# A change to a kernel

A Trainium2 kernel in raw Bass. Each change is traced through the code before it is run; then its result is given, and at the end why.

## The inputs

From the reference program:

~~~python
D_MODEL = 1024
BATCH = 1
SEQ = 1024
DEPTH = 2
DEC_BATCH = 1
DEC_SEQ = 32
PAST_LEN = 512
CHUNK = 64
QBLOCK = 128
HEAD_DIM = 64
ROPE_THETA = 10000.0
EPS = 1e-6
NEG = -1e30
A_HEADS = 4
A_KV_HEADS = 2
A_GROUP = A_HEADS // A_KV_HEADS
WINDOW = 128
B_HEADS = 4
B_SUB = HEAD_DIM // 2
C_HEADS = 4
C_NOPE = 64
C_ROPE = 32
C_QK = C_NOPE + C_ROPE
C_V = 64
C_Q_RANK = 256
C_KV_RANK = 128
M_HEADS = 4
N_MEM = 256
D_FF = 2816
CONV_W = 3
MIX_WIDTH = A_HEADS * HEAD_DIM + B_HEADS * HEAD_DIM + C_HEADS * C_V + M_HEADS * HEAD_DIM
IN_SIZES = (A_HEADS * HEAD_DIM, A_KV_HEADS * HEAD_DIM, A_KV_HEADS * HEAD_DIM,
            2 * B_HEADS * B_SUB, 2 * B_HEADS * B_SUB, B_HEADS * HEAD_DIM,
            C_Q_RANK, C_KV_RANK, C_ROPE, M_HEADS * HEAD_DIM)
IN_COLS = sum(IN_SIZES)
kernel_name = "hybrid_stream_encoder_step"
~~~

The reference program's inputs, by name, type and shape:

~~~text
x_prompt: float32 [1, 1024, 1024]
x_sample: float32 [1, 32, 1024]
cache_a_k: float32 [2, 1, 128, 2, 64]
cache_a_v: float32 [2, 1, 128, 2, 64]
cache_b_k: float32 [2, 1, 512, 8, 32]
cache_b_v: float32 [2, 1, 512, 4, 64]
cache_c_kv: float32 [2, 1, 512, 128]
cache_c_pe: float32 [2, 1, 512, 32]
cache_mem_k: float32 [2, 1, 256, 4, 64]
cache_mem_v: float32 [2, 1, 256, 4, 64]
state_conv: float32 [2, 1, 2, 5632]
mem_prompt: float32 [1, 256, 1024]
norm1_g: float32 [2, 1024]
w_in: float32 [2, 1024, 1952]
a_qn_g: float32 [2, 64]
a_kn_g: float32 [2, 64]
a_sinks: float32 [2, 4]
b_qn_g: float32 [2, 32]
b_kn_g: float32 [2, 32]
b_lambda: float32 [2, 4, 32]
b_subln_g: float32 [2, 64]
c_cq_g: float32 [2, 256]
c_ckv_g: float32 [2, 128]
c_wuq: float32 [2, 256, 384]
c_wukv: float32 [2, 128, 512]
c_qn_g: float32 [2, 96]
c_kn_g: float32 [2, 96]
m_norm_g: float32 [2, 1024]
m_wkv: float32 [2, 1024, 512]
m_qn_g: float32 [2, 64]
m_kn_g: float32 [2, 64]
w_o: float32 [2, 1024, 1024]
norm2_g: float32 [2, 1024]
f_win: float32 [2, 1024, 5632]
f_conv_w: float32 [2, 3, 5632]
f_conv_b: float32 [2, 5632]
f_wout: float32 [2, 2816, 1024]
~~~

## The kernel

This version passes the check below. Parts that the changes do not touch are left out, as marked.

~~~python
import concourse.bass as bass
from concourse import mybir
F32 = mybir.dt.float32
F32R = mybir.dt.float32r
ALU = mybir.AluOpType
ACT = mybir.ActivationFunctionType
AX = mybir.AxisListType
P = 128
DEPTH, D, SEQ, DEC, PAST = 2, 1024, 1024, 32, 512
KC = D // P
T = SEQ + DEC
PT_TILES = SEQ // P
TILES = PT_TILES + 1
BANDS, BAND = 3, T // 3
DFF = 2816
FC = DFF // P
FG = FC // 2
NEG = -1e30
EPS = 1e-6
HD = 64
NMEM = 256
ROPE_COLS = 144
COL = dict(aq=0, akv=256, bq=512, bk=768, bv=1024, cq=1280, ckv=1536, mq=1696)
PW = 256
def build_program(nc, I, O, consts):
    nc_alloc = nc.alloc_sbuf_tensor_at
    base0 = 16512
    R_C = base0
    R_H = R_C + 11520
    R_X = R_H + 2 * KC * T * 4
    R_Q = R_X + KC * T * 4
    R_V = R_Q + KC * T * 4
    R_W = R_V + 13 * 256 * 4
    R_END = 229344
    names = [0]
    class Region:
        def __init__(self, start, end):
            self.at, self.end = start, end
        def take(self, name, shape, dtype=F32):
            n = 4
            for s in shape[1:]:
                n *= s
            names[0] += 1
            t = nc_alloc(f"{name}_{names[0]}", list(shape), dtype, offset=self.at)
            self.at += (n + 31) // 32 * 32
            assert self.at <= self.end, (name, self.at - self.end)
            return t
    class Regions:
        def __init__(self, *regions):
            self.regions = regions
        def take(self, name, shape, dtype=F32):
            n = 4
            for s in shape[1:]:
                n *= s
            for r in self.regions:
                if r.at + (n + 31) // 32 * 32 <= r.end:
                    return r.take(name, shape, dtype)
            raise AssertionError(name)
    rc = Region(R_C, R_H)
    ident = rc.take("ident", [P, P])
    mean_w = rc.take("mean_w", [P, P])
    head_mean_w = rc.take("head_mean_w", [P, P])
    rope = rc.take("rope", [P, TILES, ROPE_COLS])
    cols = rc.take("cols", [P, 3, P])
    eps_c = rc.take("eps_c", [P, 1])
    lam_c = rc.take("lam_c", [P, 2])
    neglam = rc.take("neglam", [P, 1])
    subln_c = rc.take("subln_c", [P, 1])
    sink = rc.take("sink", [P, 4])
# ... lines 70 to 75 stand in the diff
    x_t = Region(R_X, R_Q).take("x_t", [P, KC, T])
    k_st = Region(R_X, R_Q).take("k_st", [P, 8, SEQ], F32R)
    c_q_t = Region(R_X, R_Q).take("c_q_t", [P, 2, T])
    mk_hi = Region(R_X, R_Q).take("mk_hi", [P, 2, 2 * NMEM], F32R)
    mk_lo = Region(R_X + 16 * NMEM, R_Q).take("mk_lo", [P, 2, 2 * NMEM], F32R)
# ... lines 81 to 83 left out
    q2_hi = Region(R_Q, R_V).take("q2_hi", [P, 2, T], F32R)
    q2_lo = Region(R_Q + 8 * T, R_V).take("q2_lo", [P, 2, T], F32R)
    v_big = Region(R_V, R_W).take("v_big", [P, 13, 256])
    sumsq = Region(R_V, R_W).take("sumsq", [P, T])
    R_VAM = R_W + 47104
    R_GAIN = R_VAM + 5120
    v_am = Region(R_VAM, R_GAIN).take("v_am", [P, 10 * 128])
    v_a = v_am[:, :].rearrange("p (t c) -> p t c", c=128)
    v_m = v_am[:, 0:1024].rearrange("p (t c) -> p t c", c=256)
    ckv_t = Region(R_W, R_END).take("ckv_t", [P, T])
    R_W2 = R_W + 5120
    kb_s = Region(R_W + 24576, R_END).take("kb_s", [P, 8, PAST + DEC], F32R)
    kc_s = Region(R_W2, R_END).take("kc_s", [P, 8, PAST + DEC], F32R)
    ps = nc.alloc_psum_tensor("ps", [P, 8, 512], F32)
    x_spill = nc.dram_tensor("x_spill", [P, KC * T], F32, kind="Internal").ap()
# ... lines 99 to 101 left out
    def sem(name):
        all_sems.append(nc.alloc_semaphore(name))
        return all_sems[-1]
    class S:
# ... lines 106 to 116 left out
        hi_done = sem("hi_done")
        lo_done = sem("lo_done")
        z_done = sem("z_done")
# ... lines 120 to 122 left out
        rt_done = sem("rt_done")
# ... lines 124 to 134 left out
        v_out = sem("v_out")
# ... lines 136 to 140 left out
        den_ready = sem("den_ready")
        pre_rotated = sem("pre_rotated")
# ... lines 143 to 152 stand in the diff
        mem_loaded = sem("mem_loaded")
        x_spilled = sem("x_spilled")
        cols_turned = sem("cols_turned")
        cols_copied = sem("cols_copied")
        mem_squared = sem("mem_squared")
        mem_root = sem("mem_root")
        mem_scaled = sem("mem_scaled")
        mem_turned = sem("mem_turned")
        mem_copied = sem("mem_copied")
# ... lines 162 to 186 left out
    def chain(eng, sem):
        count = [0]
        def link(ins):
            count[0] += 1
            ins.then_inc(sem, 1)
            eng.wait_ge(sem, count[0])
        return link
    def tile_rows(t):
        return P if t < PT_TILES else DEC
# ... lines 196 to 248 left out
    def add_squares(dve, sq, k=None):
        for k in range(KC) if k is None else [k]:
            dve.wait_ge(S.sq_done, k + 1)
            if k == 0:
                dve.tensor_copy(sumsq[:, :], sq[:, 0, :]).then_inc(S.x_sq, 1)
# ... lines 254 to 311 stand in the diff
            self.lprod = w.take("lprod", [P, 2, 32])
            self.lsum = w.take("lsum", [P, 2])
            self.lexp = w.take("lexp", [P, 2])
            self.mem = w.take("mem", [P, 2, D])
            self.mem_sq = w.take("mem_sq", [P, D])
# ... lines 317 to 324 stand in the diff
            sp.dma_start(rows[2 * c2:2 * c2 + 8, 0, :], I["norm1_g"][layer].rearrange("(c p) -> c p", p=P)).then_inc(S.par_loaded, 16)
            sp.dma_start(rows[0:c2, 0, :], cw[0]).then_inc(S.par_loaded, 16)
# ... lines 327 to 333 stand in the diff
            st = I["state_conv"][layer, 0].rearrange("j (c p) -> j c p", p=P)
            c2 = 2 * FC
            for dst, src in [
# ... lines 337 to 340 left out
                (sink[:, :], I["a_sinks"][layer].partition_broadcast(P)),
                (lam_c[:, :], consts["lam"][layer].partition_broadcast(P)),
# ... lines 343 to 418 stand in the diff
        p["computed"] = p["cached"] is None and p["raw"] is None
        p["nblk"] = {None: 0, "plain": n_el // P, "raw": 1, "hhll": p["H"], "hlhl": p["H"], "after": n_el // P,
                     "after96": p["H"]}[p["stack"]]
        p["bw"] = 96 if p["stack"] == "after96" else P
        return Piece(p)
    class Piece:
        def __init__(self, p):
            self.product, self.zw, self.w_col, self.over_w = p["product"], p["zw"], p["w_col"], p["over_w"]
            self.copies, self.zsw, self.H, self.hd = p["copies"], p["zsw"], p["H"], p["hd"]
            self.rope_half, self.rope_first, self.rope_extra = p["rope_half"], p["rope_first"], p["rope_extra"]
            self.gain, self.cached, self.raw, self.stack, self.to = p["gain"], p["cached"], p["raw"], p["stack"], p["to"]
            self.res_out, self.v_out, self.placed = p["res_out"], p["v_out"], p["placed"]
# ... lines 431 to 436 stand in the diff
        @property
# ... lines 438 to 443 left out
        def __init__(self, **parts):
            self.sync, self.tensor, self.scalar = parts["sync"], parts["tensor"], parts["scalar"]
            self.vector, self.gpsimd, self.hooks = parts["vector"], parts["gpsimd"], parts["hooks"]
    def pieces_stage(layer, pieces, start, loads=(), late_loads=(), norm=None, order=None, over_results=None, results_size=0,
                     joint=None, work=None, gains=None):
        w = Region(start, R_END)
        w_hi = w.take("w_hi", [P, KC, PW], F32R)
        w_lo = w.take("w_lo", [P, KC, PW], F32R)
        w_raw = Region(start + KC * PW * 4, R_END).take("w_raw", [P, KC, PW])
        w = work or w
        stage = w.take("stage", [P, 4, 2, PW])
        z_bank = joint["z_bank"] if joint else 0
# ... lines 456 to 463 left out
        zs = w.take("zs", [P, 2, z_n])
# ... lines 465 to 472 left out
        ss = w.take("ss", [P, 2, h_n])
        rt = w.take("rt", [P, 2, h_n])
# ... lines 475 to 480 left out
        G = order or [(p, s) for p in pieces for s in range(len(p.steps))]
# ... lines 482 to 500 left out
        first_of, last_of = {}, {}
# ... lines 502 to 504 left out
        w_pieces = [p for p in pieces if p.w_col is not None]
# ... lines 506 to 516 left out
        n_scaled, scaled = {}, 0
# ... lines 518 to 521 left out
        w_sem = (S.w_loaded0, S.w_loaded1, S.w_loaded2, S.w_loaded3)
# ... lines 523 to 572 left out
        def first_low(dve, kk):
            dve.wait_ge(S.hi_done, kk + 1)
            dve.tensor_tensor(w_lo[:, 2 * kk:2 * kk + 2, :], w_raw[:, 2 * kk:2 * kk + 2, :],
                              w_hi[:, 2 * kk:2 * kk + 2, :].bitcast(F32), ALU.subtract).then_inc(S.lo_done, 1)
        if True:
            def sync(sp):
                def load_weights(p):
                    n = w_pieces.index(p)
                    wv = I["w_in"][layer].rearrange("(k p) n -> p k n", p=P)[:, :, p.w_col:p.w_col + PW]
                    for kk in range(4):
                        if n:
# ... lines 584 to 597 stand in the diff
                    if p in w_pieces and s == 0:
                        n = w_pieces.index(p)
                        if n + 1 < len(w_pieces):
                            load_weights(w_pieces[n + 1])
                        elif late_loads:
                            sp.wait_ge(S.lo_done, 4 * len(w_pieces))
                            for to, src in late_loads:
                                sp.dma_start(to, src).then_inc(S.data_loaded0, 16)
                    if p.v_out:
# ... lines 607 to 609 left out
                        for to, src in outs:
                            sp.dma_start(to, src).then_inc(S.v_out, 16)
                            n_v += 16
                    if results_out(g):
# ... lines 614 to 621 stand in the diff
                    if sent(n):
# ... lines 623 to 627 left out
            if True:
                def multiply(pe, g):
# ... lines 630 to 642 left out
                    if p.placed:
                        q, qs = p.placed(s)
                        pe.wait_ge(S.tr_copied, tr_n[at[id(q), qs] + 1])
                    for j in range(nt):
                        c = (t0 + j) * P
                        out = ps[0:r, z_bank + z % 2, j * p.zw:(j + 1) * p.zw]
                        if p.w_col is None:
                            last = p.product(pe, t0 + j, r, out)
                        else:
# ... lines 652 to 663 stand in the diff
                    t0, nt, r = p.steps[s]
# ... lines 665 to 671 left out
                    for n, (j, b, m) in enumerate(turned(g)):
# ... lines 673 to 675 left out
                        for i in range(m):
# ... lines 677 to 689 left out
                            last = pe.transpose(ps[0:p.bw, 4 + x % 4, i * P:i * P + r], src, ident[0:r, 0:r])
# ... lines 691 to 706 stand in the diff
            def scalar(act):
                def split(p):
                    n = w_pieces.index(p)
                    for kk in range(4):
# ... lines 711 to 718 stand in the diff
                    if not p.computed:
# ... lines 720 to 722 left out
                    act.wait_ge(S.z_done, z_i[g] + 1)
                    if p.normed and n >= 2:
                        act.wait_ge(S.res_done, n - 1)
                    if p.v_out is None and p.cached is None and s == 0 and p.w_col is None:
                        act.wait_ge(S.loads_done, n_loads)
                        if late_loads and g > first_of[id(w_pieces[-1])]:
# ... lines 729 to 736 stand in the diff
                    if not p.normed:
# ... lines 738 to 743 left out
                    act.activation(sq[0:r, 0:nt * p.n_el].rearrange("p (t c) -> p t c", c=p.n_el),
                                   zv[:, :, 0:p.n_el], ACT.Square).then_inc(S.sq_done, 1)
                def root(g):
                    p, s = G[g]
                    if not p.normed:
                        return
# ... lines 750 to 763 stand in the diff
                    for n, (j, b, m) in enumerate(turned(g)):
# ... lines 765 to 786 left out
                def high(g):
                    p, s = G[g]
                    if not p.splits:
                        return
                    if p.cached is None:
                        act.wait_ge(S.res_done, n_i[g] + 1)
                    elif s == 0 and late_loads:
                        act.wait_ge(S.data_loaded0, 16 * len(late_loads))
                    src, hi, lo = split_views(g)
                    act.copy(hi, src).then_inc(S.act_hi, 1)
# ... lines 797 to 802 stand in the diff
                        high(g)
# ... lines 804 to 811 left out
                place(NG - 1)
# ... lines 813 to 826 stand in the diff
                    if p.scale is not None:
                        n = p.bw if p.late_gain else P
                        dve.tensor_scalar(p.gain_t[0:n, :], p.gain_t[0:n, :], p.scale, None, ALU.mult).then_inc(S.gain_scaled, 1)
                        dve.wait_ge(S.gain_scaled, n_scaled[id(p)])
# ... lines 831 to 867 left out
                def results(g):
# ... lines 869 to 901 left out
                    else:
                        ins = dve.tensor_tensor(rg, ug, gb, ALU.mult)
# ... lines 904 to 908 left out
                def low(g):
                    p, s = G[g]
                    if not p.splits:
                        return
                    dve.wait_ge(S.act_hi, f_i[g] + 1)
                    if p.normed:
                        dve.wait_ge(S.res_done, n_i[g] + 1)
                    elif s == 0 and late_loads:
                        dve.wait_ge(S.data_loaded0, 16 * len(late_loads))
                    src, hi, lo = split_views(g)
                    dve.tensor_tensor(lo, src, hi.bitcast(F32), ALU.subtract).then_inc(S.fin_done, 1)
                def low_turned(g):
# ... lines 921 to 928 left out
                    else:
                        dve.tensor_tensor(lo, src, hi.bitcast(F32), ALU.subtract).then_inc(S.tr_low, 1)
# ... lines 931 to 936 stand in the diff
                        low_turned(g - 1)
# ... lines 938 to 945 stand in the diff
                    p, s = G[g]
# ... lines 947 to 977 left out
    PAIRS = [(2 * i, 2, P) for i in range(4)] + [(PT_TILES, 1, DEC)]
# ... lines 979 to 981 left out
    def frames(p_out, s_out, layer, pat="h d"):
# ... lines 983 to 1290 left out
            def sync_end(sp):
                for q in range(4):
                    sp.wait_ge(o_sem[q], sent[q])
# ... lines 1294 to 1340 left out
    FOUR_HEADS = joint_of(TILES, 2, [16 * 2 * len(range(q, TILES, 4)) for q in range(4)])
# ... lines 1342 to 1379 left out
    def group_m(layer):
        norm = FirstNorm(layer)
        def mem_product(pe, t, r, out):
# ... lines 1383 to 1398 stand in the diff
            loads=[(w_mem[:, :, :], I["m_wkv"][layer].rearrange("(k p) n -> p k n", p=P)),
                   (v_m[:, 2:4, :], I["cache_mem_v"][layer, 0].rearrange("(t p) h d -> p t (h d)", p=P))],
            late_loads=[(kc[:, :, :], I["cache_mem_k"][layer, 0].rearrange("(t p) h d -> p t (h d)", p=P))],
            norm=norm))
# ... lines 1403 to 1407 left out
    def pieces_b(layer):
        vo = frames(O["p_b_v"], O["s_b_v"], layer)
        ko = frames(O["p_b_k"], O["s_b_k"], layer)
        kc = Region(R_W + 16384, R_END).take("kc", [P, 4, 256])
# ... lines 1412 to 1418 stand in the diff
        bk = piece(PAIRS, w_col=COL["bk"], copies=zs_copy, zsw=256, H=8, hd=32, rope_half=16, gain=I["b_kn_g"][layer],
                   stack="hhll", to=lambda t: (k_st, 0, t * P) if t < PT_TILES else (kb_s, 0, PAST),
                   res_out=lambda t0, nt, r, rv: [(ko(t0, nt), rv)])
# ... lines 1422 to 1426 left out
        return pieces_stage(layer, [bq, bk, bv, cached], R_W, order=order + [(bv, 4)], over_results=kb_s, results_size=17408,
                     joint=FOUR_HEADS, gains=Region(R_GAIN, R_END),
                     loads=[(v_big[:, 8:12, :], I["cache_b_v"][layer, 0].rearrange("(t p) h d -> p t (h d)", p=P))],
                     late_loads=[(kc[:, :, :], I["cache_b_k"][layer, 0].rearrange("(t p) h d -> p t (h d)", p=P))])
# ... lines 1431 to 1435 left out
    def pieces_a(layer):
        room = Regions(Region(R_W, R_W + 16384), Region(R_W + 20992, R_W + 24064), Region(R_W + 40960, R_VAM))
        kc = Region(R_W + 24064, R_W + 24576).take("kc", [P, P])
        def v_tiles(t0, nt):
            a = t0 if t0 < PT_TILES else 9
            return slice(a, a + nt)
# ... lines 1442 to 1459 left out
        return pieces_stage(layer, [
# ... lines 1461 to 1467 stand in the diff
                  stack="after", to=lambda t: (ak_hi, ak_lo, SEQ)),
# ... lines 1469 to 1474 left out
    def pieces_c(layer):
# ... lines 1476 to 1489 left out
        cq = piece(PAIRS, w_col=COL["cq"], copies=zs_copy, zsw=256, H=1, hd=256, gain=I["c_cq_g"][layer],
                   stack="plain", to=lambda t: (c_q_t, 0, t * P))
        q_up = piece(SINGLES, product=q_product, placed=lambda s: (cq, s // 2), zw=384, zsw=384, copies=zs_copy, H=4, hd=96,
# ... lines 1493 to 1499 stand in the diff
        def keys(steps, latents, shared, v_tile, placed, to):
            def product(pe, t, r, out):
                return pe.matmul(out, latents(t, r), w_ukv[:, :], start=True, stop=True)
            def copies(t0, nt, r, bank, zs):
                b4 = bank.rearrange("p t (h c) -> p (t h) c", c=128)
                z4 = zs.rearrange("p t (h c) -> p (t h) c", c=96)
                return [(z4[:, :, 0:64], b4[:, :, 0:64]),
                        (v_big[0:r, v_tile(t0), :].rearrange("p (h c) -> p h c", c=64), b4[:, :, 64:128])]
# ... lines 1508 to 1524 left out
        return pieces_stage(layer, pieces, R_W2, order=order, joint=FOUR_HEADS,
            loads=[(w_uq[:, :, :], I["c_wuq"][layer].rearrange("(k p) n -> p k n", p=P))],
            late_loads=[(w_ukv[:, :], I["c_wukv"][layer]),
                        (lat_in[:, :, :], I["cache_c_kv"][layer, 0].rearrange("(t p) c -> p t c", p=P)),
                        (cpe_s[:, :, :], I["cache_c_pe"][layer, 0].rearrange("(t p) c -> p t c", p=P))])
# ... lines 1530 to 1548 left out
        stage = w.take("stage", [P, 2, KC, P])
        w_hi = w.take("w_hi", [P, 3, KC, P], F32R)
        w_lo = w.take("w_lo", [P, 3, KC, P], F32R)
# ... lines 1552 to 1554 left out
        by_token = [4, 5, 2, 3]
        units = [(k, part) for k in by_token for part in range(3)]
        w_sem = (S.w_loaded0, S.w_loaded1)
# ... lines 1558 to 1596 left out
                def high(i):
                    act.wait_ge(f_sem[i], 16)
                    act.copy(h_hi[:, by_feature[i], :], o_in[:, i, :]).then_inc(S.hi_done, 1)
# ... lines 1600 to 1635 left out
                def low(i):
                    k = by_feature[i]
                    dve.wait_ge(S.hi_done, i + 1)
                    dve.tensor_tensor(h_lo[:, k, :], o_in[:, i, :], h_hi[:, k, :].bitcast(F32), ALU.subtract).then_inc(S.lo_done, 1)
# ... lines 1640 to 1741 left out
        stage = w.take("stage", [P, 2, 1024])
        w_hi = w.take("w_hi", [P, 3, 1024], F32R)
        w_lo = w.take("w_lo", [P, 3, 1024], F32R)
# ... lines 1745 to 1751 left out
        rinv = w.take("rinv", [P, T])
        gain0 = 2 * 2 * FC + 8
        mean_banks = (6, 7, 6)
        w_sem = (S.w_loaded0, S.w_loaded1)
# ... lines 1756 to 1864 left out
                def mean(b):
                    pe.matmul(ps[:, mean_banks[b], 0:BAND], mean_w[:, :], sumsq[:, b * BAND:(b + 1) * BAND],
                              start=True, stop=True).then_inc(S.norm_mean, 1)
# ... lines 1868 to 1937 left out
                def high(i, par, j):
                    q = j // 2
                    act.wait_ge(S.prod_done, 2 * i + q + 1)
                    if not (isinstance(i, int) and i < 2):
                        act.wait_ge(S.down_done, 8 * (i - 1))
                    act.copy(act_hi[:, par, q, :], prod[:, :]).then_inc(S.act_hi, 1)
# ... lines 1944 to 2020 left out
                def low(i, par, j):
                    q = j // 2
                    dve.wait_ge(S.act_hi, 2 * i + q + 1)
                    dve.tensor_tensor(act_lo[:, par, q, :], prod[:, :], act_hi[:, par, q, :].bitcast(F32), ALU.subtract).then_inc(S.act_lo, 1)
# ... lines 2025 to 2145 left out
def kernel(**inputs):
# ... lines 2147 to 2152 left out
    for name in _INS:
        a = _np.ascontiguousarray(inputs[name])
        arrays[f"in_{name}"] = a
        ins[name] = nc.dram_tensor(f"in_{name}", a.shape, _mybir.dt.from_np(a.dtype), kind="ExternalInput").ap()
# ... lines 2157 to 2164 left out
~~~

## The check

Each version is built for the chip and then run in the instruction-level simulator with its race detector on. The run must end, and the outputs must be finite and agree with the reference within bounds. A version can fail by a data race, a semaphore race, a deadlock, NaN or inf, wrong values, a read of memory that it has not written, or a refusal by the build. The simulator fills memory that was never written with NaN and refuses most reads of bytes that still belong to an earlier tile.

## Change 1, to the kernel above

~~~diff
--- before.py
+++ after.py
@@ -70,6 +70,8 @@
     negsink = rc.take("negsink", [P, 4])
     cpe_all = rc.take("cpe_all", [P, TILES, 32])
     conv_st = rc.take("conv_st", [P, 2, 2, 2 * FC])
+    e_tok = rc.take("e_tok", [P, TILES])
+    r_tok = rc.take("r_tok", [P, TILES])
     rh = Region(R_H, R_X)
     h_hi = rh.take("h_hi", [P, KC, T], F32R)
     h_lo = rh.take("h_lo", [P, KC, T], F32R)
@@ -143,10 +145,11 @@
         norm_mean = sem("norm_mean")
         norm_root = sem("norm_root")
         norm_inv = sem("norm_inv")
-        norm_h = sem("norm_h")
+        norm_eps = sem("norm_eps")
+        mem_eps = sem("mem_eps")
+        mem_inv = sem("mem_inv")
         norm_hi = sem("norm_hi")
         norm_lo = sem("norm_lo")
-        norm_lo_pool = sem("norm_lo_pool")
         norm_step = sem("norm_step")
         par_loaded = sem("par_loaded")
         rest_loaded = sem("rest_loaded")
@@ -254,58 +257,12 @@
             else:
                 dve.wait_ge(S.x_sq, k)
                 dve.tensor_tensor(sumsq[:, :], sumsq[:, :], sq[:, k % 2, :], ALU.add).then_inc(S.x_sq, 1)
-    POOL_LO = (1, 3, 5)
-    class Norm:
-        def __init__(self, col0, banks, w):
-            self.col0, self.banks = col0, banks
-            self.root = w.take("root", [P, T])
-            self.rinv = w.take("rinv", [P, T])
-            self.h = w.take("h", [P, 2, T])
-        def mean(self, pe):
-            for b in range(BANDS):
-                pe.matmul(ps[:, self.banks[b], 0:BAND], mean_w[:, :], sumsq[:, b * BAND:(b + 1) * BAND],
-                          start=True, stop=True).then_inc(S.norm_mean, 1)
-        def roots(self, act):
-            for b in range(BANDS):
-                act.wait_ge(S.norm_mean, b + 1)
-                act.activation(self.root[:, b * BAND:(b + 1) * BAND], ps[:, self.banks[b], 0:BAND], ACT.Sqrt,
-                               bias=eps_c[:, 0:1]).then_inc(S.norm_root, 1)
-        def inverses(self, dve):
-            for b in range(BANDS):
-                dve.wait_ge(S.norm_root, b + 1)
-                dve.reciprocal(self.rinv[:, b * BAND:(b + 1) * BAND], self.root[:, b * BAND:(b + 1) * BAND]).then_inc(S.norm_inv, 1)
-            dve.wait_ge(S.norm_inv, BANDS)
-        def high(self, act, k):
-            act.wait_ge(S.norm_h, k + 1)
-            act.copy(h_hi[:, k, :], self.h[:, k % 2, :]).then_inc(S.norm_hi, 1)
-        def low(self, eng, k, sem):
-            eng.wait_ge(S.norm_hi, k + 1)
-            eng.wait_ge(S.norm_h, k + 1)
-            eng.tensor_tensor(h_lo[:, k, :], self.h[:, k % 2, :], h_hi[:, k, :].bitcast(F32), ALU.subtract).then_inc(sem, 1)
-        def scaled(self, dve):
-            for k in range(KC + 1):
-                if k < KC:
-                    if k >= 2:
-                        dve.wait_ge(S.norm_hi, k - 1)
-                        self.wait_low(dve, k - 2)
-                    g = self.col0 + k
-                    dve.scalar_tensor_tensor(self.h[:, k % 2, :], x_t[:, k, :], cols[:, 0, g:g + 1], self.rinv[:, :],
-                                             ALU.mult, ALU.mult).then_inc(S.norm_h, 1)
-                if k >= 1 and k - 1 not in POOL_LO:
-                    self.low(dve, k - 1, S.norm_lo)
-        def pool_low(self, pool):
-            for k in POOL_LO:
-                self.low(pool, k, S.norm_lo_pool)
-        def wait_low(self, eng, k):
-            if k in POOL_LO:
-                eng.wait_ge(S.norm_lo_pool, POOL_LO.index(k) + 1)
-            else:
-                eng.wait_ge(S.norm_lo, sum(1 for q in range(k + 1) if q not in POOL_LO))
-    class FirstNorm(Norm):
+    class FirstNorm:
         NROW = (112, 88, 89)
+        MEAN_STEP = 32
         def __init__(self, layer):
-            w = Region(R_Q, R_V)
-            Norm.__init__(self, 2 * 2 * FC, (2, 3, 7), w)
+            w = Region(R_Q + 16 * T, R_V)
+            self.col0 = 2 * 2 * FC
             self.layer = layer
             self.rows = w.take("rows", [P, 3, P])
             self.lamv = w.take("lamv", [P, 4, 32])
@@ -317,8 +274,10 @@
             self.mss = w.take("mss", [P, 2])
             self.mrt = w.take("mrt", [P, 2])
             self.mri = w.take("mri", [P, 2])
+            self.e_mem = w.take("e_mem", [P, 2])
+            self.roots = w.take("roots", [P, TILES])
             self.mem_t = Region(R_V + 4 * T, R_W).take("mem_t", [P, KC, NMEM])
-        def sync(self, sp):
+        def sync(self, sp, weights, gains):
             layer, rows = self.layer, self.rows
             cw = I["f_conv_w"][layer].rearrange("j (c p) -> j c p", p=P)
             c2 = 2 * FC
@@ -327,7 +286,10 @@
             sp.dma_start(rows[c2:2 * c2, 0, :], cw[1]).then_inc(S.par_loaded, 16)
             sp.dma_start(rows[2 * c2 + 8:2 * c2 + 16, 0, :], I["norm2_g"][layer].rearrange("(c p) -> c p", p=P)).then_inc(S.par_loaded, 16)
             sp.dma_start(rows[2 * c2 + 16:2 * c2 + 24, 0, :], I["m_norm_g"][layer].rearrange("(c p) -> c p", p=P)).then_inc(S.par_loaded, 16)
+            weights(sp)
             sp.dma_start(self.mem[:, :, :], I["mem_prompt"][0].rearrange("(t p) d -> p t d", p=P)).then_inc(S.mem_loaded, 16)
+            gains(sp)
+            sp.dma_start(x_spill, x_t[:, :, :].rearrange("p k t -> p (k t)")).then_inc(S.x_spilled, 16)
         def sync_rest(self, sp):
             layer, rows = self.layer, self.rows
             cw = I["f_conv_w"][layer].rearrange("j (c p) -> j c p", p=P)
@@ -343,76 +305,109 @@
                 (self.lamv[:, :, :], I["b_lambda"][layer].partition_broadcast(P)),
             ]:
                 sp.dma_start(dst, src).then_inc(S.rest_loaded, 16)
-            sp.dma_start(x_spill, x_t[:, :, :].rearrange("p k t -> p (k t)")).then_inc(S.x_spilled, 16)
-        def sync_end(self, sp):
             sp.wait_ge(S.x_spilled, 16)
+            sp.wait_ge(S.norm_hi, KC)
+            sp.wait_ge(S.norm_lo, KC)
         def columns(self, pe, n):
             pe.wait_ge(S.par_loaded, 5 * 16) if n == 0 else pe.wait_ge(S.rest_loaded, 9 * 16)
+            if n:
+                pe.wait_ge(S.mem_copied, KC - 2 + 2 * (n - 1))
             r = self.NROW[n]
-            pe.transpose(ps[:, 4 + n, 0:r], self.rows[0:r, n, :], ident[0:r, 0:r]).then_inc(S.cols_turned, 1)
+            pe.transpose(ps[:, (2, 2, 3)[n], 0:r], self.rows[0:r, n, :], ident[0:r, 0:r]).then_inc(S.cols_turned, 1)
         def tensor(self, pe):
-            self.mean(pe)
+            for t in range(TILES):
+                r = tile_rows(t)
+                last = pe.matmul(ps[0:r, 3, self.MEAN_STEP * t:self.MEAN_STEP * (t + 1)], sumsq[:, t * P:t * P + r],
+                                 mean_w[:, 0:self.MEAN_STEP], start=True, stop=True)
+            last.then_inc(S.norm_mean, 1)
             self.columns(pe, 0)
-            pe.wait_ge(S.mem_scaled, 2)
-            for n in range(4):
+        def tensor_mem(self, pe, n):
+            if n == 0:
+                pe.wait_ge(S.mem_loaded, 16)
                 pe.wait_ge(S.cols_copied, 1)
-                pe.wait_ge(S.norm_root, BANDS)
-                for k in (2 * n, 2 * n + 1):
-                    for t in range(2):
-                        last = pe.transpose(ps[:, 4 + n, (k % 2) * NMEM + t * P:(k % 2) * NMEM + (t + 1) * P],
-                                            self.mem[:, t, k * P:(k + 1) * P], ident[:, :])
-                last.then_inc(S.mem_turned, 1)
-            pe.wait_ge(S.mem_copied, KC)
+                pe.wait_ge(S.norm_root, 2)
+                pe.wait_ge(S.norm_eps, 2)
+            if n >= 2:
+                pe.wait_ge(S.mem_copied, 2 * (n - 1))
+            for k in (2 * n, 2 * n + 1):
+                for t in range(2):
+                    last = pe.transpose(ps[:, 2 + n % 2, (k % 2) * NMEM + t * P:(k % 2) * NMEM + (t + 1) * P],
+                                        self.mem[:, t, k * P:(k + 1) * P], ident[:, :])
+            last.then_inc(S.mem_turned, 1)
         def tensor_rest(self, pe):
             for n in (1, 2):
                 self.columns(pe, n)
-        def scalar(self, act):
-            self.roots(act)
-            act.wait_ge(S.mem_loaded, 16)
-            for t in range(2):
-                if t:
-                    act.wait_ge(S.mem_squared, t)
-                act.activation(self.mem_sq[:, :], self.mem[:, t, :], ACT.Square, accum_out=self.mss[:, t:t + 1]).then_inc(S.mem_squared, 1)
-            act.wait_ge(S.mem_squared, 2)
-            act.activation(self.mrt[:, :], self.mss[:, :], ACT.Sqrt, scale=1.0 / D, bias=eps_c[:, 0:1]).then_inc(S.mem_root, 1)
+        def means(self, r, t0, t1):
+            return ps[0:r, 3, self.MEAN_STEP * t0:self.MEAN_STEP * t1].rearrange("p (t c) -> p t c", c=self.MEAN_STEP)[:, :, 0]
+        def high(self, act, k):
+            act.mul(h_hi[:, k, :], x_t[:, k, :], cols[:, 0, self.col0 + k:self.col0 + k + 1]).then_inc(S.norm_hi, 1)
+        def low(self, dve, k):
+            dve.wait_ge(S.norm_hi, k + 1)
+            dve.scalar_tensor_tensor(h_lo[:, k, :], x_t[:, k, :], cols[:, 0, self.col0 + k:self.col0 + k + 1],
+                                     h_hi[:, k, :].bitcast(F32), ALU.mult, ALU.subtract).then_inc(S.norm_lo, 1)
+        def scalar(self, act, split_part):
+            act.wait_ge(S.norm_mean, 1)
+            for r, t0, t1 in ((P, 0, PT_TILES), (DEC, PT_TILES, TILES)):
+                act.activation(self.roots[0:r, t0:t1], self.means(r, t0, t1), ACT.Sqrt, bias=eps_c[0:r, 0:1]).then_inc(S.norm_root, 1)
             act.wait_ge(S.cols_turned, 1)
-            act.copy(cols[:, 0, 0:self.NROW[0]], ps[:, 4, 0:self.NROW[0]]).then_inc(S.cols_copied, 1)
+            act.copy(cols[:, 0, 0:self.NROW[0]], ps[:, 2, 0:self.NROW[0]]).then_inc(S.cols_copied, 1)
             act.wait_ge(S.cols_copied, 1)
-            for k in range(KC):
+            for kk in range(4):
+                split_part(kk)
+                self.high(act, 2 * kk)
+                self.high(act, 2 * kk + 1)
+        def scalar_mem(self, act, n):
+            if n == 0:
+                act.wait_ge(S.mem_loaded, 16)
+                for t in range(2):
+                    if t:
+                        act.wait_ge(S.mem_squared, t)
+                    act.activation(self.mem_sq[:, :], self.mem[:, t, :], ACT.Square, accum_out=self.mss[:, t:t + 1]).then_inc(S.mem_squared, 1)
+                act.wait_ge(S.mem_squared, 2)
+                act.activation(self.mrt[:, :], self.mss[:, :], ACT.Sqrt, scale=1.0 / D, bias=eps_c[:, 0:1]).then_inc(S.mem_root, 1)
+            for k in range(4 * n, 4 * n + 4):
                 act.wait_ge(S.mem_turned, k // 2 + 1)
-                act.mul(self.mem_t[:, k, :], ps[:, 4 + k // 2, (k % 2) * NMEM:(k % 2 + 1) * NMEM],
+                act.mul(self.mem_t[:, k, :], ps[:, 2 + (k // 2) % 2, (k % 2) * NMEM:(k % 2 + 1) * NMEM],
                         cols[:, 0, 104 + k:105 + k]).then_inc(S.mem_copied, 1)
-                if k >= 3:
-                    self.high(act, k - 3)
-            for k in range(KC - 3, KC):
-                self.high(act, k)
+        def scalar_rest(self, act):
             for n in (1, 2):
                 act.wait_ge(S.cols_turned, n + 1)
-                act.copy(cols[:, n, 0:self.NROW[n]], ps[:, 4 + n, 0:self.NROW[n]]).then_inc(S.cols_copied, 1)
+                act.copy(cols[:, n, 0:self.NROW[n]], ps[:, (2, 2, 3)[n], 0:self.NROW[n]]).then_inc(S.cols_copied, 1)
+        def scalar_last(self, act):
             act.wait_ge(S.lam_summed, 1)
             act.activation(self.lexp[:, :], self.lsum[:, :], ACT.Exp).then_inc(S.lam_exp, 1)
-        def vector(self, dve):
-            link = chain(dve, S.norm_step)
-            self.inverses(dve)
+        def vector(self, dve, split_part):
+            dve.wait_ge(S.norm_root, 2)
+            for r, t0, t1 in ((P, 0, PT_TILES), (DEC, PT_TILES, TILES)):
+                dve.tensor_scalar(e_tok[0:r, t0:t1], self.means(r, t0, t1), EPS, EPS, ALU.add, ALU.mult).then_inc(S.norm_eps, 1)
+            for r, t0, t1 in ((P, 0, PT_TILES), (DEC, PT_TILES, TILES)):
+                dve.reciprocal(r_tok[0:r, t0:t1], self.roots[0:r, t0:t1]).then_inc(S.norm_inv, 1)
+            dve.wait_ge(S.cols_copied, 1)
+            for kk in range(4):
+                split_part(kk)
+                self.low(dve, 2 * kk)
+                self.low(dve, 2 * kk + 1)
+        def vector_mem(self, dve):
             dve.wait_ge(S.mem_root, 1)
-            link(dve.reciprocal(self.mri[:, :], self.mrt[:, :]))
-            for t in range(2):
-                dve.tensor_scalar(self.mem[:, t, :], self.mem[:, t, :], self.mri[:, t:t + 1], None, ALU.mult).then_inc(S.mem_scaled, 1)
-            dve.wait_ge(S.cols_copied, 1)
-            self.scaled(dve)
+            dve.reciprocal(self.mri[:, :], self.mrt[:, :]).then_inc(S.mem_inv, 1)
+            dve.tensor_scalar(self.e_mem[:, :], self.mss[:, :], 1.0 / D, EPS, ALU.mult, ALU.add).then_inc(S.mem_eps, 1)
+            dve.wait_ge(S.mem_eps, 1)
+            dve.tensor_scalar(self.e_mem[:, :], self.e_mem[:, :], EPS, None, ALU.mult).then_inc(S.mem_eps, 1)
+        def vector_rest(self, dve, link):
             dve.wait_ge(S.rest_loaded, 9 * 16)
             dve.wait_ge(S.cols_copied, 3)
             link(dve.tensor_scalar(negsink[:, :], sink[:, :], -1.0, None, ALU.mult))
             link(dve.tensor_scalar(subln_c[:, :], cols[:, 2, 88:89], lam_c[:, 1:2], None, ALU.mult))
             link(dve.tensor_tensor(self.lprod[:, :, :], self.lamv[:, 0::2, :], self.lamv[:, 1::2, :], ALU.mult))
             dve.tensor_reduce(self.lsum[:, :], self.lprod[:, :, :], AX.X, ALU.add).then_inc(S.lam_summed, 1)
+        def vector_last(self, dve, link):
             dve.wait_ge(S.lam_exp, 1)
             link(dve.tensor_tensor(neglam[:, :], self.lexp[:, 1:2], self.lexp[:, 0:1], ALU.subtract))
             link(dve.tensor_tensor(neglam[:, :], neglam[:, :], lam_c[:, 0:1], ALU.subtract))
     def piece(steps, **args):
         p = dict(product=None, zw=PW, w_col=None, over_w=False, copies=None, zsw=0, H=0, hd=0, rope_half=0,
                  rope_first=False, rope_extra=False, gain=None, scale=None, cached=None, raw=None, stack=None, to=None,
-                 res_out=None, v_out=None, placed=None, late_gain=False, shared=None)
+                 res_out=None, v_out=None, placed=None, late_gain=False, shared=None, eps=eps_c)
         p.update(args)
         n_el = p["H"] * p["hd"]
         p["steps"], p["n_el"] = steps, n_el
@@ -431,6 +426,7 @@
             self.steps, self.n_el, self.computed, self.nblk, self.bw = p["steps"], p["n_el"], p["computed"], p["nblk"], p["bw"]
             self.gain_t, self.scale = None, p["scale"]
             self.late_gain, self.shared = p["late_gain"], p["shared"]
+            self.eps = p["eps"] if self.w_col is None else e_tok
         @property
         def normed(self):
             return self.computed and self.n_el > 0
@@ -584,14 +580,12 @@
                             sp.wait_ge(S.lo_done, 4 * (n - 1) + kk + 1)
                         sp.dma_start(stage[:, kk, :, :], wv[:, 2 * kk:2 * kk + 2, :]).then_inc(w_sem[kk], 16)
                 if norm:
-                    norm.sync(sp)
-                if not joint:
+                    norm.sync(sp, lambda sp: load_weights(w_pieces[0]), first_gains)
+                    norm.sync_rest(sp)
+                elif not joint:
                     first_gains(sp)
                 for to, src in loads:
                     sp.dma_start(to, src).then_inc(S.loads_done, 16)
-                if norm:
-                    load_weights(w_pieces[0])
-                    norm.sync_rest(sp)
                 n_v = 0
                 for g, (p, s) in enumerate(G):
                     t0, nt, r = p.steps[s]
@@ -614,8 +608,6 @@
                         sp.wait_ge(S.res_done, n_i[g] + 1)
                         for to, src in results_out(g):
                             sp.dma_start(to, src).then_inc(res_sem[n_i[g] % 2], 16)
-                if norm:
-                    norm.sync_end(sp)
                 if n_v:
                     sp.wait_ge(S.v_out, n_v)
                 for n in range(max(0, len(normed_steps) - 2), len(normed_steps)):
@@ -652,12 +644,27 @@
                             for k in range(KC):
                                 if s == 0 and j == 0 and k % 2 == 0:
                                     pe.wait_ge(S.lo_done, 4 * w_pieces.index(p) + k // 2 + 1)
-                                if norm and g == first_of[id(w_pieces[0])] and j == 0:
-                                    norm.wait_low(pe, k)
                                 pe.matmul(out, h_hi[:, k, c:c + r], w_hi[:, k, :], start=(k == 0), stop=False)
                                 pe.matmul(out, h_hi[:, k, c:c + r], w_lo[:, k, :], start=False, stop=False)
                                 last = pe.matmul(out, h_lo[:, k, c:c + r], w_hi[:, k, :], start=False, stop=(k == KC - 1))
                     last.then_inc(S.z_done, 1)
+            def multiply_first_two(pe):
+                for j in range(2):
+                    for k in range(KC):
+                        if j == 0 and k % 2 == 0:
+                            pe.wait_ge(S.lo_done, k // 2 + 1)
+                        if j == 0:
+                            pe.wait_ge(S.norm_lo, k + 1)
+                        for g in range(2):
+                            p, s = G[g]
+                            t0, nt, r = p.steps[s]
+                            c = (t0 + j) * P
+                            out = ps[0:r, z_bank + g, j * p.zw:(j + 1) * p.zw]
+                            pe.matmul(out, h_hi[:, k, c:c + r], w_hi[:, k, :], start=(k == 0), stop=False)
+                            pe.matmul(out, h_hi[:, k, c:c + r], w_lo[:, k, :], start=False, stop=False)
+                            last = pe.matmul(out, h_lo[:, k, c:c + r], w_hi[:, k, :], start=False, stop=(k == KC - 1))
+                            if j == 1 and k == KC - 1:
+                                last.then_inc(S.z_done, 1)
             def tensor(pe):
                 def turn(g):
                     p, s = G[g]
@@ -691,16 +698,21 @@
                         last.then_inc(S.tr_done, 1)
                 if norm:
                     norm.tensor(pe)
-                if not joint:
+                    multiply_first_two(pe)
+                    norm.tensor_mem(pe, 0)
+                    norm.tensor_mem(pe, 1)
+                elif not joint:
                     for g in range(2):
                         multiply(pe, g)
-                        if norm and g == 0:
-                            norm.tensor_rest(pe)
                 for g in range(NG):
+                    if norm and g == 3:
+                        pe.wait_ge(S.mem_copied, KC)
                     if g + 2 < NG:
                         multiply(pe, g + 2)
-                    if norm and g == 0:
-                        pe.wait_ge(S.cols_copied, 3)
+                    if norm and g in (1, 2):
+                        norm.tensor_mem(pe, g + 1)
+                    if norm and g == 3:
+                        norm.tensor_rest(pe)
                     if joint and g == 0:
                         pe.wait_ge(S.o_copied, joint["outs"])
                     turn(g)
@@ -711,8 +723,11 @@
                         act.wait_ge(w_sem[kk], 16 * (n + 1))
                         act.copy(w_hi[:, 2 * kk:2 * kk + 2, :], stage[:, kk, :, :]).then_inc(S.hi_done, 1)
                 if norm:
-                    norm.scalar(act)
-                if start_split is not None and not joint:
+                    def split_part(kk):
+                        act.wait_ge(w_sem[kk], 16)
+                        act.copy(w_hi[:, 2 * kk:2 * kk + 2, :], stage[:, kk, :, :]).then_inc(S.hi_done, 1)
+                    norm.scalar(act, split_part)
+                elif start_split is not None and not joint:
                     split(start_split)
                 def take(g):
                     p, s = G[g]
@@ -729,8 +744,12 @@
                             act.wait_ge(S.data_loaded0, 16 * len(late_loads))
                     bank = ps[0:r, z_bank + z_i[g] % 2, 0:nt * p.zw].rearrange("p (t c) -> p t c", c=p.zw)
                     zv = zs[0:r, n % 2, 0:nt * p.zsw].rearrange("p (t c) -> p t c", c=p.zsw) if p.normed else None
-                    for to, src in p.copies(t0, nt, r, bank, zv):
-                        last = act.copy(to, src)
+                    for to, src, *by_token in p.copies(t0, nt, r, bank, zv):
+                        if by_token:
+                            for j in range(nt):
+                                last = act.mul(to[:, j], src[:, j], by_token[0][0:r, t0 + j:t0 + j + 1])
+                        else:
+                            last = act.copy(to, src)
                     last.then_inc(S.z_copied, 1)
                     if g in split_after:
                         split(split_after[g])
@@ -750,14 +769,22 @@
                     t0, nt, r = p.steps[s]
                     n = n_i[g]
                     act.wait_ge(S.ss_done, n + 1)
-                    act.activation(rt[0:r, n % 2, 0:nt * p.H], ss[0:r, n % 2, 0:nt * p.H], ACT.Sqrt, scale=1.0 / p.hd,
-                                   bias=eps_c[0:r, 0:1]).then_inc(S.rt_done, 1)
+                    if p.eps is eps_c:
+                        last = act.activation(rt[0:r, n % 2, 0:nt * p.H], ss[0:r, n % 2, 0:nt * p.H], ACT.Sqrt, scale=1.0 / p.hd,
+                                              bias=eps_c[0:r, 0:1])
+                    else:
+                        for j in range(nt):
+                            own = slice(j * p.H, (j + 1) * p.H)
+                            last = act.activation(rt[0:r, n % 2, own], ss[0:r, n % 2, own], ACT.Sqrt, scale=1.0 / p.hd,
+                                                  bias=p.eps[0:r, t0 + j:t0 + j + 1])
+                    last.then_inc(S.rt_done, 1)
                 over_free = [False]
                 def place(g):
                     p, s = G[g]
                     t0, nt, r = p.steps[s]
                     if norm and g == 0:
                         act.wait_ge(S.x_spilled, 16)
+                        act.wait_ge(S.norm_lo, KC)
                     if joint and g == 0:
                         for q in range(4):
                             act.wait_ge(joint["o_sem"][q], joint["sent"][q])
@@ -797,6 +824,14 @@
                 take(0)
                 root(0)
                 for g in range(NG):
+                    if norm and g in (1, 2):
+                        norm.scalar_mem(act, g - 1)
+                    if norm and g == 4:
+                        act.wait_ge(S.mem_inv, 1)
+                        act.wait_ge(S.mem_eps, 2)
+                        norm.scalar_rest(act)
+                    if norm and g == 6:
+                        norm.scalar_last(act)
                     early = G[g][0].cached is not None and G[g][0].splits
                     if early:
                         place(g - 1)
@@ -813,14 +848,19 @@
             def vector(dve):
                 link = chain(dve, S.dve_step)
                 if norm:
-                    norm.vector(dve)
+                    def split_part(kk):
+                        dve.wait_ge(S.hi_done, kk + 1)
+                        dve.tensor_tensor(w_lo[:, 2 * kk:2 * kk + 2, :], stage[:, kk, :, :],
+                                          w_hi[:, 2 * kk:2 * kk + 2, :].bitcast(F32), ALU.subtract).then_inc(S.lo_done, 1)
+                    norm.vector(dve, split_part)
+                    norm_link = chain(dve, S.norm_step)
                 def split(p):
                     n = w_pieces.index(p)
                     for kk in range(4):
                         dve.wait_ge(S.hi_done, 4 * n + kk + 1)
                         dve.tensor_tensor(w_lo[:, 2 * kk:2 * kk + 2, :], stage[:, kk, :, :],
                                           w_hi[:, 2 * kk:2 * kk + 2, :].bitcast(F32), ALU.subtract).then_inc(S.lo_done, 1)
-                if start_split is not None and not joint:
+                if start_split is not None and not joint and not norm:
                     split(start_split)
                 dve.wait_ge(S.small_loaded, n_small)
                 for p in normed:
@@ -931,6 +971,12 @@
                 sum_squares(0)
                 for g in range(NG):
                     results(g)
+                    if norm and g == 2:
+                        norm.vector_mem(dve)
+                    if norm and g == 4:
+                        norm.vector_rest(dve, norm_link)
+                    if norm and g == 6:
+                        norm.vector_last(dve, norm_link)
                     if g + 1 < NG:
                         sum_squares(g + 1)
                     if g >= 1:
@@ -938,8 +984,6 @@
                     low(g)
                 low_turned(NG - 1)
             def gpsimd(pool):
-                if norm:
-                    norm.pool_low(pool)
                 steps = [g for g in range(NG) if G[g][0].rope_first or G[g][0].shared is not None]
                 turned_steps = 0
                 for i, g in enumerate(steps):
@@ -1383,16 +1427,16 @@
             for k in range(KC):
                 last = pe.matmul(out, norm.mem_t[:, k, t * P:(t + 1) * P], w_mem[:, k, :], start=(k == 0), stop=(k == KC - 1))
             return last
-        w_mem = Region(R_W2, R_END).take("w_mem", [P, KC, 512])
+        w_mem = Region(R_X + 9472, R_Q).take("w_mem", [P, KC, 512])
         kc = Region(R_W2 + 16384, R_END).take("kc", [P, 2, 256])
         one_stage(pieces_stage(layer, [
-            piece([(0, 1, P), (1, 1, P)], product=mem_product, over_w=True, zw=512, zsw=256, H=4, hd=HD,
-                  copies=lambda t0, nt, r, bank, zs: [(zs, bank[:, :, 0:256]), (v_m[:, t0:t0 + 1, :], bank[:, :, 256:512])],
-                  gain=I["m_kn_g"][layer], stack="after", to=lambda t: (mk_hi, mk_lo, t * P),
+            piece(PAIRS, w_col=COL["mq"], copies=zs_copy, zsw=256, H=4, hd=HD, gain=I["m_qn_g"][layer], scale=HD ** -0.5,
+                  late_gain=True, stack="after", to=lambda t: (q2_hi, q2_lo, t * P)),
+            piece([(0, 1, P), (1, 1, P)], product=mem_product, zw=512, zsw=256, H=4, hd=HD,
+                  copies=lambda t0, nt, r, bank, zs: [(zs, bank[:, :, 0:256]), (v_m[:, t0:t0 + 1, :], bank[:, :, 256:512], norm.mri)],
+                  gain=I["m_kn_g"][layer], eps=norm.e_mem, stack="after", to=lambda t: (mk_hi, mk_lo, t * P),
                   res_out=lambda t0, nt, r, rv: [(O["p_mem_k"][layer, 0, t0 * P:(t0 + 1) * P].rearrange("p h d -> p (h d)").unsqueeze(1), rv)],
                   v_out=lambda t0, nt, r: [(O["p_mem_v"][layer, 0, t0 * P:(t0 + 1) * P].rearrange("p h d -> p (h d)"), v_m[:, t0, :])]),
-            piece(PAIRS, w_col=COL["mq"], copies=zs_copy, zsw=256, H=4, hd=HD, gain=I["m_qn_g"][layer], scale=HD ** -0.5,
-                  late_gain=True, stack="after", to=lambda t: (q2_hi, q2_lo, t * P)),
             piece([(0, 1, P), (1, 1, P)], H=4, hd=HD, cached=lambda s: kc[:, s, :],
                   stack="after", to=lambda t: (mk_hi, mk_lo, NMEM + t * P)),
         ], R_W2,
@@ -1412,7 +1456,7 @@
         def v_tiles(t0, nt):
             a = t0 if t0 < PT_TILES else 12
             return slice(a, a + nt)
-        bv = piece(PAIRS, w_col=COL["bv"], copies=lambda t0, nt, r, bank, zs: [(v_big[0:r, v_tiles(t0, nt), :], bank)],
+        bv = piece(PAIRS, w_col=COL["bv"], copies=lambda t0, nt, r, bank, zs: [(v_big[0:r, v_tiles(t0, nt), :], bank, r_tok)],
                    v_out=lambda t0, nt, r: [(vo(t0, nt), v_big[0:r, v_tiles(t0, nt), :])])
         bq = piece(PAIRS, w_col=COL["bq"], copies=zs_copy, zsw=256, H=8, hd=32, rope_half=16, gain=I["b_qn_g"][layer],
                    scale=32 ** -0.5, stack="hlhl", to=lambda t: (q_st, 0, t * P))
@@ -1461,7 +1505,7 @@
             piece(PAIRS, w_col=COL["aq"], copies=aq_copies, zsw=256, H=4, hd=HD, rope_half=32, gain=I["a_qn_g"][layer], scale=HD ** -0.5,
                   stack="after", to=lambda t: (q2_hi, q2_lo, t * P)),
             piece(PAIRS, w_col=COL["akv"], zsw=128, H=2, hd=HD, rope_half=32, gain=I["a_kn_g"][layer],
-                  copies=lambda t0, nt, r, bank, zs: [(zs, bank[:, :, 0:128]), (v_a[0:r, v_tiles(t0, nt), :], bank[:, :, 128:256])],
+                  copies=lambda t0, nt, r, bank, zs: [(zs, bank[:, :, 0:128]), (v_a[0:r, v_tiles(t0, nt), :], bank[:, :, 128:256], r_tok)],
                   stack="after", to=lambda t: (ak_hi, ak_lo, t * P if t < PT_TILES else SEQ + P),
                   res_out=a_k_out, v_out=a_v_out),
             piece([(0, 1, P)], H=2, hd=HD, cached=lambda s: kc[:, :],
@@ -1493,7 +1537,7 @@
                      rope_first=True, gain=I["c_qn_g"][layer], scale=96 ** -0.5, stack="after96",
                      late_gain=True,
                      to=lambda t: (q_st[:, 0::2, :], q_st[:, 1::2, :], t * P))
-        ckv = piece(PAIRS, w_col=COL["ckv"], zsw=160, copies=lambda t0, nt, r, bank, zs: [(zs, bank[:, :, 0:160])],
+        ckv = piece(PAIRS, w_col=COL["ckv"], zsw=160, copies=lambda t0, nt, r, bank, zs: [(zs[:, :, 0:128], bank[:, :, 0:128]), (zs[:, :, 128:160], bank[:, :, 128:160], r_tok)],
                     H=1, hd=128, rope_extra=True, gain=I["c_ckv_g"][layer], stack="plain", to=lambda t: (ckv_t, None, t * P),
                     res_out=lambda t0, nt, r, rv: [(co(t0, nt), rv), (po(t0, nt), cpe_all[0:r, t0:t0 + nt, :])])
         lat = piece([(t, 1, P) for t in range(4)], raw=lambda s: lat_in[:, s, :], stack="raw", to=lambda t: (ckv_s, None, t * P))
~~~

### Trace

1. Hunks in order.
 - Constants: `e_tok`, `r_tok` added to the R_C region.
 - Semaphores: `norm_h` and `norm_lo_pool` go; `norm_eps`, `mem_eps` and `mem_inv` come.
 - `Norm` removed. `FirstNorm` starts at `R_Q + 16 * T`, with `e_mem` and `roots` added.
 - `sync`: weights before mem, gains and spill. `sync_rest` ends with waits on the spill, `norm_hi` and `norm_lo`.
 - Compute methods: means per token in bank 3, columns in banks 2, 2, 3, mem transposes in banks 2 and 3; `h_hi`/`h_lo` hold x times gain, unnormalised.
 - Pieces: `eps` field, by-token scaling in `take`, per-tile bias in `root`.
 - Stage: `multiply_first_two`; mem work spread over g = 1 to 6; pool work removed.
 - Group m: mq first, then mem, then cached. `w_mem` moves to `R_X + 9472`, `over_w` dropped.
 - b, a, c: v parts and the ckv extra columns scaled by `r_tok`.

2. Space. R_C: three 512s are 1536, rope 9·144·4 = 5184, cols 1536, six small takes 192, `cpe_all` 1152, `conv_st` 2·2·44·4 = 704, making 10304. Two new takes of 64 give 10432, below 11520. FirstNorm has 32T − 16T = 16896 bytes: rows 1536, lamv 512, lprod 256, lsum and lexp 64, mem 8192, mem_sq 4096, four takes of 32, roots 64, total 14848. `q2_lo` ends at R_Q + 16T, exactly where FirstNorm begins, so mq placements miss mem. `mem_t` ends at 4224 + 8192 = 12416 of 13312.

3. Is the algebra right? With r² = ms + EPS, norm of z/r is z / sqrt(mean z² + EPS·r²). `e_tok` is `EPS, EPS, ALU.add, ALU.mult`, that is (ms + EPS)·EPS. `root` uses it as bias with scale 1/hd. `e_mem` is mss/D + EPS, then times EPS, the same form. Unnormalised outputs need 1/r: bv, the v half of akv and ckv columns 128:160 take `r_tok`; mem v takes `norm.mri`. The normalised ckv columns 0:128 stay plain and use `e_tok`. `q_up` and keys, without `w_col`, read normalised latents and keep `eps_c`. No printed unnormalised consumer is missed; `aq_copies` and `zs_copy` are left out, but their pieces only normalise.

4. Means. The stationary operand is `sumsq[:, t*P:t*P + r]`, so outputs land by token on partitions 0:r. Tile 0 fills columns 0:32, tile 4 128:160, tile 8 256:288 on 32 partitions; 288 of 512. Each matmul is start and stop, so clearing written bits over the bank harms nothing; data stay. The increment sits on the last matmul, and matmuls finish in program order.

5. Bank 3 and bank 2. ACT reads bank 3 after `norm_mean`; DVE reads it only after `dve.wait_ge(S.norm_root, 2)`, so the readers do not collide. Meanwhile PE writes bank 2 for the columns. `tensor_mem(0)` waits `cols_copied` 1, `norm_root` 2 and `norm_eps` 2 before touching bank 2, and this also covers bank 3 for n = 1. For n = 2, `mem_copied` 2 frees bank 2; for n = 3, `mem_copied` 4 frees bank 3. `columns(1)` waits 6 (k = 4, 5 gone from bank 2), `columns(2)` waits 8. Turns use 4 to 7 and products 0 and 1.

6. First multiplies. For j = 0, k = 0: waits `lo_done` 1, `norm_lo` 1, then three matmuls in bank 0 and three in bank 1. k = 4 needs `lo_done` 3 and `norm_lo` 5; k = 7 needs 4 and 8. Two groups are open at once, but in different banks. j = 1 starts at columns 256 once j = 0 has stopped. `z_done` rises for g = 0, then g = 1. ACT alternates `split_part(kk)`, `high(2kk)`, `high(2kk+1)`, and DVE follows through `hi_done` and `norm_hi`; each wait is met by an earlier ACT instruction.

7. Does the start deadlock? SP sends the rows, then the weights (n = 0 has no wait), mem, gains, spill and the nine rest loads before its first wait. PE `columns(0)` needs 5·16, which five DMAs supply. ACT then passes `cols_turned` 1. SP's waits on `norm_hi` and `norm_lo` 8 depend on nothing issued after them. The loop starts.

8. Loop order. PE before the loop: mem(0), mem(1). PE g = 1: multiply(3), mem(2), turn(1); g = 2: multiply(4), mem(3). ACT g = 1 runs `scalar_mem(0)`, needing `mem_turned` 2; ACT g = 2 needs 4. Can PE reach mem(3) with ACT stopped there? It needs turn(1), hence results(1) on root(1), apparently ACT iteration 0; multiply(4) needs take(2) and mem(3) needs `mem_copied` 4, both from ACT iteration 1. The place and turn waits are partly left out, but the printed order has no cycle.

9. Later trips. PE g = 3 waits `mem_copied` 8, given in ACT g = 2, then multiply(5) and both column turns. DVE g = 2 gives `mem_inv` and `mem_eps` after `mem_root` from ACT g = 1. ACT g = 4 waits these before take(5) reads `norm.mri`, so that scalar is written in time. DVE g = 4 needs `cols_copied` 3 from the start of ACT g = 4. ACT g = 6 needs `lam_summed` from DVE g = 4; DVE g = 6 then needs `lam_exp`. NG is 5 + 2 + 2 = 9, so all six trips occur.

10. `w_mem` over `x_t`: 9472 to 25856 of 33792. Readers of `x_t` are `high`, `low` and the spill. `sync_rest` waits all three before `loads` are issued. `mk_hi` and `mk_lo` occupy 0 to 8192, written only after place(0)'s `x_spilled` and `norm_lo` waits. Does PE wait for `w_mem`? That line falls among left-out ones (630–642); ACT's sibling wait for products is keyed on `w_col`, not `over_w`. Not decided by print.

11. `kc` shares R_W2 + 16384 with `stage`; SP waits `lo_done` 4 first, after both ACT and DVE have read stage.

12. Same-engine hazards. The Trainium skill warns that VectorE read-after-write needs a semaphore. `e_mem` in place waits `mem_eps` 1; `mri` and `r_tok` are not reread by DVE. ACT's cols reread waits `cols_copied` 1, and the mss reread waits `mem_squared` 2. `e_tok` reaches ACT through `ss_done`, a later increment on DVE's FIFO.

13. Operands: `scalar_tensor_tensor` has two SBUF tensors from partition 0 and one column scalar; `act.mul` with a column scalar was already used. PSUM reads are strided fp32, legal. GpSimd loses work and touches no PSUM.

14. Removed names `norm_h`, `POOL_LO` and `wait_low` have no printed remaining use. `start_split` sits in hidden lines; its printed uses are guarded for norm on both engines.

15. Weighing: no fault followed to the end. The riskiest access is `w_mem` landing on `x_t`, closed by `sp.wait_ge(S.norm_lo, KC)` with the two waits beside it. The residual doubt is the unseen wait in `multiply`. The forecast is a pass.

Verdict before the run: it passes the check (chance of passing: 77 in 100).

### Result

The version passed the check. It also gave the right result on a Trainium2 chip.

## Why change 1 passed

A near version failed with a data race:

~~~text
PsumBankConflict: PSUM bank conflict (core 0): Activation READ(ps) and the earlier DVE READ(ps) both use PSUM bank 3, partitions 0-31, and nothing orders them: the earlier instruction is DVE instruction #15 and engine Activation is only synchronized with DVE instructions through #13.
Prior Instruction I-965 : DVE TensorScalarPtr out=[dt.float32@e_tok_14_62_set+8:[[9, 32], [1, 1]]] in=[dt.float32@ps_set+1792:[[4096, 32], [32, 1]], 0.000001, 0.000001] op0=AluOpType.add reverse0=False op1=AluOpType.mult reverse1=False apply_transpose=False is_tensor_scalar_addr=False is_scalar_tensor_tensor=False is_tensor_tensor_scan=False negate_second_output=False  update:S[norm_eps]++1
[cut]
~~~

From that version to this one (the hunks that bear on the fault; 6 others are left out):

~~~diff
--- before.py
+++ after.py
@@ -374,11 +374,11 @@
                 act.wait_ge(S.cols_turned, n + 1)
                 act.copy(cols[:, n, 0:self.NROW[n]], ps[:, (2, 2, 3)[n], 0:self.NROW[n]]).then_inc(S.cols_copied, 1)
+        def scalar_last(self, act):
             act.wait_ge(S.lam_summed, 1)
             act.activation(self.lexp[:, :], self.lsum[:, :], ACT.Exp).then_inc(S.lam_exp, 1)
         def vector(self, dve, split_part):
-            dve.wait_ge(S.norm_mean, 1)
+            dve.wait_ge(S.norm_root, 2)
             for r, t0, t1 in ((P, 0, PT_TILES), (DEC, PT_TILES, TILES)):
                 dve.tensor_scalar(e_tok[0:r, t0:t1], self.means(r, t0, t1), EPS, EPS, ALU.add, ALU.mult).then_inc(S.norm_eps, 1)
-            dve.wait_ge(S.norm_root, 2)
             for r, t0, t1 in ((P, 0, PT_TILES), (DEC, PT_TILES, TILES)):
                 dve.reciprocal(r_tok[0:r, t0:t1], self.roots[0:r, t0:t1]).then_inc(S.norm_inv, 1)
~~~

The easiest place to break is the means in PSUM bank 3. ACT reads them for `self.roots` and DVE reads them for `e_tok`, both after the nine mean matmuls, whose last one increments `norm_mean`. The passing version starts DVE with `dve.wait_ge(S.norm_root, 2)`, and both ACT reads increment `norm_root`, so they have completed before DVE touches the bank.

In the near version DVE waited only on `norm_mean`, the event that also releases ACT; its `norm_root` wait stood after the `e_tok` operations. I-965 is the second of these: it writes `e_tok` at offset 8 for 32 partitions and reads `ps` at element 1792 = 3·512 + 256, tile 8's column in bank 3. The opposing ACT instruction is cut off. It is likely a Sqrt read for `self.roots`: later ACT reads of bank 3 follow PE's `norm_eps` wait.

The rule is in the message, and the PSUM page agrees: two engines on one bank and quadrant collide even when both only read.

Later PE writes to bank 3 are held by `pe.wait_ge(S.norm_eps, 2)` and the `mem_copied` waits. The algebra holds exactly: the bias (ms + EPS)·EPS cancels the missing factor.

The trace in hindsight. The forecast was right. Step 5 decided it: it quoted the moved `norm_root` wait and concluded that the two readers of bank 3 do not collide, which is the conflict of the near version. Step 15 ranked `w_mem` over `x_t` as riskier, but the reasons given for bank 3 stand. Steps 8, 9 and 10 rested partly on left-out lines: the place of `take` in the loop, the turn waits, and the wait for `w_mem` in `multiply`. The simulator pass settles these for its checks: no deadlock, and no unordered read of `w_mem`. The chip run adds only that the result was right there.

To carry over. When a change lets two engines read values from one PSUM bank and quadrant, check that one engine's reads wait on the other's completion; a shared wait on the producing matmul releases both together, and read against read still collides.
